# A change to a kernel

A Trainium2 kernel in raw Bass. Each change is traced through the code before it is run; then its result is given, and at the end why.

## The inputs

From the reference program:

~~~python
D_MODEL = 1024
BATCH = 1
SEQ = 512
DEPTH = 2
N_HEADS = 8
HEAD_DIM = 64
ATTN_WIDTH = N_HEADS * HEAD_DIM
CONV_CH = 512
CONV_K = 31
D_FF = 2816
D_PLE = 256
Q_BLOCK = 128
EPS = 1e-6
FFN_RES = 0.5
Q0 = 0
K0 = Q0 + ATTN_WIDTH
V0 = K0 + ATTN_WIDTH
F0 = V0 + ATTN_WIDTH
C0 = F0 + N_HEADS
GA0 = C0 + 2 * CONV_CH
GC0 = GA0 + D_MODEL
IN_COLS = GC0 + D_MODEL
DEPTH_2 = 4
N_MIXERS = 4
N_A = (DEPTH_2 + 3) // 4
N_B = (DEPTH_2 + 2) // 4
N_C = (DEPTH_2 + 1) // 4
N_D = DEPTH_2 // 4
NEG_INF = -1e30
SSM_WIDTH = D_MODEL
SSM_GROUP = 16
SSM_GROUPS = SSM_WIDTH // SSM_GROUP
SSM_STATE = 64
DT_MIN = 1e-3
DT_MAX = 1e-1
SWA_HEADS = D_MODEL // HEAD_DIM
SWA_KV_HEADS = SWA_HEADS // 8
SWA_WIDTH = SWA_HEADS * HEAD_DIM
WINDOW = 128
REL_BUCKETS = 32
REL_MAX_DIST = 128
MLA_HEADS = 16
MLA_NOPE = 64
MLA_ROPE = 32
MLA_V = 64
MLA_KV_RANK = 256
MLA_Q_RANK = 768
MLA_WIDTH = MLA_HEADS * MLA_V
ROPE_BASE = 10000.0
SGU_WIDTH = D_MODEL
SGU_CHUNK = 128
SGU_GROUPS = 16
def setup_inputs(seed=0):
    out = dict(first_inputs(seed))
    for name, value in second_inputs(seed + 1).items():
        if name != "x":
            out[name + "_2"] = value
    return out
def setup_inputs(seed=0):
    import zlib
    import numpy as np
    out = dict(_drawn_inputs(seed))
    spreads = {}
    factors = {}
    for name, (base, spread) in spreads.items():
        noise = np.random.default_rng([zlib.crc32(name.encode()), seed]).standard_normal(out[name].shape)
        drawn = base * np.exp(spread * noise) if base else spread * noise
        out[name] = __import__('jax').numpy.asarray(drawn.astype(out[name].dtype))
    for name, factor in factors.items():
        out[name] = (out[name] * factor).astype(out[name].dtype)
    return out
~~~

## The kernel

This version passes the check below. Parts that the changes do not touch are left out, as marked.

~~~python
import collections
from contextlib import ExitStack, contextmanager
import concourse.bass as bass
import numpy as np
from concourse import mybir
F32 = mybir.dt.float32
F32R = mybir.dt.float32r
BF16 = mybir.dt.bfloat16
I32 = mybir.dt.int32
ALU = mybir.AluOpType
ACT = mybir.ActivationFunctionType
AX = mybir.AxisListType
P = 128
# ... lines 14 to 18 left out
SEQ = 512
D = 1024
DC = D // P
TT = SEQ // P
HEADS, HD = 8, 64
ATTN = HEADS * HD
CONV_CH, CONV_K = 512, 31
CC = CONV_CH // P
FF = 2816
FC = FF // P
PLE = 256
GROUP, GROUPS, STATE = 16, 64, 64
ST = GROUPS * STATE // P
TC = 8
NC = SEQ // TC
SWA_HEADS = 16
WINDOW = 128
MLA_HEADS, NOPE, ROPE, MLA_V = 16, 64, 32, 64
KV_RANK, Q_RANK = 256, 768
QK = NOPE + ROPE
# ... lines 39 to 43 left out
        self.sem = handle
        self.total = 0
    def reserve(self, n):
        base = self.total
        self.total += n
        return base
class Order:
    def __init__(self, handle):
        self.sem = handle
# ... lines 53 to 57 left out
    def next(self):
        self.n += 1
        self.last = (self.sem, self.value())
        return self.sem, 1
# ... lines 62 to 85 left out
        sem = lambda n: Signal(ctx.enter_context(nc.semaphore(n)))
# ... lines 87 to 123 left out
        self.ps = ctx.enter_context(nc.psum_tensor("ps", [P, 8, SEQ], F32))
# ... lines 125 to 136 left out
class Gemm(Step):
    needs = ()
# ... lines 139 to 236 left out
    def tensor(self, e):
        m = self.m
        assert self.root is None or self.iters == 1
        for sem, value in self.needs:
            e.wait_ge(sem, value)
        with repeat(e, self.iters) as i:
            for t, n, j, a in self.walk():
# ... lines 244 to 247 left out
                H, L = t.rhs
                for x, (src, k, k0) in enumerate(t.units):
# ... lines 250 to 262 left out
                    for c in range(k):
                        last = x == len(t.units) - 1 and c == k - 1
                        mm = e.matmul(out, m.WL[:, s, c, 0:t.cols], H[:, k0 + c, :], start=False, stop=last)
                    mm.then_inc(m.unit_done.sem, 1)
# ... lines 267 to 317 left out
    def frees(self):
        self.m.vec.last = self.freed
        return self.freed[0], 1
    def split(self, e, high, low, src):
        v = self.m.vec
        e.wait_ge(*v.last)
        e.tensor_copy(high, src).then_inc(*v.next())
        e.wait_ge(*v.last)
        self.si += 1
        e.tensor_tensor(low, src, high.bitcast(F32), ALU.subtract).then_inc(*v.gives(self.m.splits.sem, self.s0 + self.i * self.splits_per + self.si))
    def split_gain(self, e, high, low, src, gain):
        v = self.m.vec
        e.wait_ge(*v.last)
        e.tensor_scalar(high, src, gain, None, ALU.mult).then_inc(*v.next())
        e.wait_ge(*v.last)
        self.si += 1
        e.scalar_tensor_tensor(low, src, gain, high.bitcast(F32), ALU.mult, ALU.subtract).then_inc(*v.gives(self.m.splits.sem, self.s0 + self.i * self.splits_per + self.si))
    def square(self, e, src):
        m, v = self.m, self.m.vec
        e.wait_ge(*v.last)
        e.tensor_tensor(m.SQ[:], src, src, ALU.mult).then_inc(*v.next())
# ... lines 339 to 341 left out
    def residual(self, e, i, ps, alpha, gain):
        m = self.m
        x = m.X[:, i, :] if isinstance(i, int) else m.X[:, bass.ds(i, 1), :]
        e.scalar_tensor_tensor(x, ps, alpha, x, ALU.mult, ALU.add).then_inc(*self.frees())
# ... lines 346 to 379 left out
class ChunkRoot(Root):
# ... lines 381 to 384 left out
    def tensor_chunk(self, e, c):
        m = self.m
        e.wait_ge(m.x_squared.sem, self.renorm.r0 + c + 1)
        mm = e.matmul(m.ps[:, 7, :], m.ONES[:], self.renorm.squared(c), start=(c == 0), stop=(c == DC - 1))
        mm.then_inc(m.stat.sem, 1) if c == DC - 1 else mm.then_inc(m.square_used.sem, 1)
# ... lines 390 to 422 left out
class Thread:
# ... lines 424 to 433 left out
    def go(self, engine, e, n=None):
        if engine not in self.begun:
# ... lines 436 to 443 left out
    frees = Gemm.frees
# ... lines 445 to 502 left out
class Flips(Step):
    def __init__(self, m, groups, needs=(), splits=0, squares=0, tiles_out=True):
        self.m, self.groups, self.needs = m, groups, list(needs)
# ... lines 506 to 511 left out
    def tensor(self, e):
        m = self.m
        for sem, value in self.needs:
# ... lines 515 to 520 left out
    def vector(self, e):
        m = self.m
        self.i = self.si = self.qi = 0
        for g, (_, vec) in enumerate(self.groups):
            e.wait_ge(m.flips.sem, self.b + g + 1)
            self.freed = (m.flip_free.sem, self.b + g + 1)
# ... lines 527 to 529 left out
    frees = Gemm.frees
# ... lines 531 to 533 left out
class VectorStep(Step):
    def __init__(self, m, body, asks=(), splits=0, squares=0, root=None, needs=()):
        self.m, self.body, self.asks, self.needs = m, body, list(asks), list(needs)
# ... lines 537 to 552 left out
    def vector(self, e):
# ... lines 554 to 556 left out
        for sem, value in self.needs:
# ... lines 558 to 573 left out
class Renorm(Step):
    def __init__(self, m, gain, next_gain, y):
# ... lines 576 to 581 left out
        self.h0 = m.x_high.reserve(n)
# ... lines 583 to 601 left out
    def vector(self, e):
        m, v = self.m, self.m.vec
        self.root.vector(e)
        def low(c):
            e.wait_ge(m.x_high.sem, self.h0 + c + 1)
# ... lines 607 to 631 left out
class Chunked:
    squared = Renorm.squared
    def __init__(self, m, gain):
# ... lines 635 to 637 left out
        self.h0, self.s0 = m.x_high.reserve(n), m.splits.reserve(n)
# ... lines 639 to 647 left out
    def low(self, e, c):
        if self.gain is not None:
            m, v = self.m, self.m.vec
            e.wait_ge(m.x_new.sem, self.x0 + c + 1)
            e.wait_ge(m.x_high.sem, self.h0 + c + 1)
# ... lines 653 to 664 left out
class Attention(Step):
    def __init__(self, m, buf, heads, q, k, v, out, scale, bias=None, mask=None, sink=None,
                 blocks=lambda n: n + 1, needs=(), splits=0):
        self.m, self.buf, self.heads = m, buf, heads
        self.q, self.k, self.v, self.out, self.scale = q, k, v, out, scale
        self.bias, self.mask, self.sink, self.blocks, self.needs = bias, mask, sink, blocks, list(needs)
        n = heads * TT
# ... lines 672 to 674 left out
        self.h0 = m.head_out.reserve(heads)
# ... lines 676 to 678 left out
    def tensor(self, e):
        m = self.m
        for sem, value in self.needs:
            e.wait_ge(sem, value)
        m.wait_tiles(e, self.t0)
        for x in range(self.n + 3):
            if x < self.n:
                h, n = divmod(x, TT)
# ... lines 687 to 690 left out
                mm = e.matmul(out, self.q(h, n), self.k(h, n), start=True, stop=self.mask is None)
                if self.mask is not None:
                    mm = e.matmul(m.ps[:, 2 + x % 2, kk - P:kk], m.IDENTB[:], self.mask, start=False, stop=True)
                mm.then_inc(m.scored.sem, 1)
            if 2 <= x < self.n + 2:
                a = x - 2
                h, n = divmod(a, TT)
# ... lines 698 to 700 left out
                for j in range(self.blocks(n)):
                    mm = e.transpose(m.ps[:, 4 + a % 2, j * P:(j + 1) * P], self.buf.S[:, a % 3, j * P:(j + 1) * P], m.IDENT[:])
                mm.then_inc(m.flipped.sem, 1)
            if x >= 3:
                a = x - 3
                h, n = divmod(a, TT)
                e.wait_ge(m.turned.sem, self.b + a + 1)
                if n == 0 and self.h0 + h > 1:
                    e.wait_ge(m.head_out.sem, self.h0 + h - 1)
                p0 = HD * (h % 2)
                nb = self.blocks(n)
                for j in range(nb):
                    mm = e.matmul(m.ps[p0:p0 + HD, 6 + h % 2, n * P:(n + 1) * P], self.v(h, n, j),
                                  self.buf.PT[:, a % 2, j * P:(j + 1) * P], start=(j == 0), stop=(j == nb - 1))
                mm.then_inc(m.valued.sem, 1)
    def vector(self, e):
        m, v, B = self.m, self.m.vec, self.buf
        self.i = self.si = 0
        for x in range(self.n + 4):
            if x < self.n:
                h, n = divmod(x, TT)
# ... lines 722 to 757 left out
            if x >= 4 and (x - 4) % TT == TT - 1:
                h = (x - 4) // TT
                e.wait_ge(m.valued.sem, self.b + x - 3)
                p0 = HD * (h % 2)
                self.freed = (m.head_out.sem, self.h0 + h + 1)
                self.out(self, e, h, m.ps[p0:p0 + HD, 6 + h % 2, :], p0)
        e.wait_ge(*v.last)
    def scalar(self, e):
        m, B = self.m, self.buf
        for x in range(self.n + 2):
            if x < self.n:
                h, n = divmod(x, TT)
# ... lines 770 to 774 left out
                src = m.ps[:, 2 + x % 2, 0:kk] if self.bias is None else B.S[:, x % 3, 0:kk]
                if self.sink is not None:
                    e.activation(B.ES[:, c:c + 1], self.sink(h), ACT.Exp, bias=B.NM[:, c:c + 1], scale=self.scale)
                e.activation(B.S[:, x % 3, 0:kk], src, ACT.Exp, bias=B.NM[:, c:c + 1], scale=self.scale,
                             accum_out=B.RS[:, c:c + 1]).then_inc(m.exped.sem, 1)
            if x >= 2:
# ... lines 781 to 783 left out
                if self.b + a > 1:
                    e.wait_ge(m.valued.sem, self.b + a - 1)
                e.activation(B.PT[:, a % 2, 0:kk], m.ps[:, 4 + a % 2, 0:kk], ACT.Copy).then_inc(m.turned.sem, 1)
    split = Gemm.split
    frees = Gemm.frees
class Heads(Thread):
    LAG = 2
    def __init__(self, m, buf, heads, q, k, v, out, add=None, mask=None, blocks=lambda n: n + 1, needs=()):
        super().__init__(m)
        self.buf, self.heads = buf, heads
        self.q, self.k, self.v, self.out, self.add, self.mask = q, k, v, out, add, mask
        self.blocks, self.needs = blocks, list(needs)
        self.n = heads * TT
# ... lines 797 to 804 stand in the diff
    def scores(self, e, s):
        m = self.m
        if self.b + 2 * s > 0:
            e.wait_ge(m.exped.sem, self.b + 2 * s)
        both = [(2 * s + p,) + self.block(2 * s + p) for p in range(2)]
        out = lambda x, n: m.ps[:, 2 + x % 2, 0:self.blocks(n) * P]
        for x, h, n in both:
# ... lines 812 to 819 left out
    def tensor(self, e):
        m, lag = self.m, self.LAG
        for sem, value in self.needs:
            e.wait_ge(sem, value)
        m.wait_tiles(e, self.t0)
        for s in range(self.pairs + lag + 1):
            if s < self.pairs:
                self.scores(e, s)
            if lag <= s < self.pairs + lag:
                for a in (2 * (s - lag), 2 * (s - lag) + 1):
                    h, n = self.block(a)
                    e.wait_ge(m.normed.sem, self.b + a + 1)
                    if self.b + a > 1:
                        e.wait_ge(m.turned.sem, self.b + a - 1)
                    for j in range(self.blocks(n)):
                        mm = e.transpose(m.ps[:, 4 + a % 2, j * P:(j + 1) * P], self.buf.S[:, a % 4, j * P:(j + 1) * P], m.IDENT[:])
                    mm.then_inc(m.flipped.sem, 1)
            if s >= lag + 1:
# ... lines 838 to 849 stand in the diff
            yield
    def vector(self, e):
        m, v, B = self.m, self.m.vec, self.buf
        for s in range(self.pairs + self.LAG + 2):
            if s < self.pairs:
                for x in (2 * s, 2 * s + 1):
                    kk = self.blocks(s % TT) * P
# ... lines 857 to 860 left out
            if 1 <= s <= self.pairs:
# ... lines 862 to 873 left out
            self.heads_out(e, s - self.LAG - 2)
            yield
        e.wait_ge(*v.last)
    def heads_out(self, e, s):
        m = self.m
        if s < 0 or s % TT != TT - 1:
            return
        c = s // TT
        e.wait_ge(m.valued.sem, self.b + 2 * s + 2)
        self.freed = (m.head_out.sem, self.h0 + c + 1)
        self.out(self, e, c, m.ps[:, 6 + c % 2, :])
    def values(self, e, h, n, x):
        pass
    def scalar(self, e):
        m, B = self.m, self.buf
        for s in range(self.pairs + self.LAG):
            if s < self.pairs:
                for x in (2 * s, 2 * s + 1):
                    kk = self.blocks(s % TT) * P
                    c = x % 4
                    e.wait_ge(m.maxed.sem, self.b + x + 1)
# ... lines 895 to 901 left out
    def turned(self, e, s):
        m, B = self.m, self.buf
        if s < 0:
            return
        for a in (2 * s, 2 * s + 1):
            kk = self.blocks(s % TT) * P
            e.wait_ge(m.flipped.sem, self.b + a + 1)
            if self.b + a > 1:
                e.wait_ge(m.valued.sem, self.b + a - 1)
# ... lines 911 to 916 stand in the diff
        self.scale, self.bias, self.sink, self.gate = scale, bias, sink, gate
        self.g0 = m.head_gated.reserve(heads // 2)
    def scores(self, e, s):
        m = self.m
        if self.b + 2 * s > 0:
            e.wait_ge(m.maxed.sem, self.b + 2 * s)
        for x in (2 * s, 2 * s + 1):
            h, n = self.block(x)
            e.matmul(m.ps[:, 2 + x % 2, 0:self.blocks(n) * P], self.q(h, n), self.k(h, n), start=True, stop=True).then_inc(m.scored.sem, 1)
    def vector(self, e):
        m, v, B = self.m, self.m.vec, self.buf
        for s in range(self.pairs + self.LAG + 2):
            if s < self.pairs:
# ... lines 930 to 945 left out
            if 1 <= s <= self.pairs:
# ... lines 947 to 966 left out
            self.heads_out(e, a)
            yield
        e.wait_ge(*v.last)
    def scalar(self, e):
        m, B = self.m, self.buf
        for s in range(self.pairs + self.LAG):
            if s < self.pairs:
# ... lines 974 to 982 left out
            if s < self.pairs and s % TT == 2:
                self.gate(e, s // TT).then_inc(m.head_gated.sem, 1)
            yield
class LatentHeads(Heads):
    def __init__(self, m, *args, turn, to, ready, **kw):
        super().__init__(m, *args, **kw)
# ... lines 989 to 997 left out
    def scores(self, e, s):
# ... lines 999 to 1002 left out
        lo, hi, bank = self.blocks_of(h, n, 2 * s)
# ... lines 1004 to 1007 left out
        super().scores(e, s)
    def values(self, e, h, n, x):
        lo, hi, bank = self.blocks_of(h, n, x)
        if hi > lo:
            e.activation(self.to(h, slice(lo, hi)), bank.rearrange("p (t x) -> p t x", x=P), ACT.Copy)
# ... lines 1013 to 1046 left out
def build(nc, out, a):
    with ExitStack() as ctx:
        m = Machine(nc, ctx)
        sem = lambda n: Signal(ctx.enter_context(nc.semaphore(n)))
# ... lines 1051 to 1053 left out
        m.flipped, m.turned, m.valued, m.head_out = sem("flipped"), sem("turned"), sem("valued"), sem("head_out")
# ... lines 1055 to 1082 left out
        IDENTB = m.IDENTB = sb("IDENTB", [P, P], BF16)
        MASKF = sb("MASKF", [P, P])
        MASKB = sb("MASKB", [P, P], BF16)
        PICK = sb("PICK", [P, HEADS], F32R)
        BFC = sb("BFC", [HEADS, 2])
        B = Buf()
        B.MX, B.NM, B.RS, B.RI, B.ES = [sb(n, [P, 4]) for n in ("MX", "NM", "RSUM", "RINV", "ESINK")]
# ... lines 1090 to 1101 left out
        with ExitStack() as ph:
            G = sb("G", [P, 2 * DC, SEQ], F32, ph)
            Y = sb("Y", [P, CC, SEQ], F32, ph)
            with ExitStack() as sub:
                YP = sb("YP", [P, CC, SEQ], F32, sub)
                QKV = sb("QKV", [P, 3 * CC, SEQ], F32, sub)
                CA = sb("CA", [P, CC, SEQ + CONV_K - 1], F32, sub)
                V = sb("V", [P, TT, ATTN], F32, sub)
                B.S, B.PT = sb("S", [P, 4, SEQ], F32, sub), sb("PT", [P, 2, SEQ], F32, sub)
# ... lines 1111 to 1116 left out
        with ExitStack() as ph:
            UF, ZG = sb("UF", [P, DC, SEQ], F32, ph), sb("ZG", [P, DC, SEQ], F32, ph)
            with ExitStack() as sub:
                U2 = sb("U2", [P, ST, 2, NC], F32, sub)
                MT = sb("MT", [P, 2, 2 * 4, P], F32, sub)
                BB, CC_ = sb("BB", [P, 2, ST, GROUP], F32, sub), sb("CC_", [P, 2, ST, GROUP], F32, sub)
# ... lines 1123 to 1126 left out
                KONST = sb("KONST", [P, 4 + GROUP], F32, sub)
# ... lines 1128 to 1141 left out
        with ExitStack() as ph:
            QB, ZB = sb("QB", [P, DC, SEQ], F32, ph), sb("ZB", [P, DC, SEQ], F32, ph)
# ... lines 1144 to 1157 left out
        with ExitStack() as ph:
            ZC = sb("ZC", [P, DC, SEQ], F32, ph)
            YC = sb("YC", [P, DC, SEQ], F32, ph)
            QM = YC
            U2H, U2L = sb("U2H", [P, DC, SEQ], F32R, ph), sb("U2L", [P, DC, SEQ], F32R, ph)
            KM = sb("KM", [P, DC, SEQ], F32, ph)
# ... lines 1164 to 1181 left out
        add = steps.append
        n_stage = [col["_g"], col["_0"] - col["_g"], col["_1"] - col["_0"], 2 * ST, CONV_K * CC, CONV_K * CC]
        rates = 3
        class Start(Step):
            def tensor(self, e):
                e.sem_inc(m.unit_done.sem, 1)
            def columns(self, e, q):
                cols = slice(q * 2 * P, (q + 1) * 2 * P)
# ... lines 1190 to 1203 left out
            def gpsimd(self, e):
                e.sem_inc(m.low_ready.sem, RAW_SLOTS)
                r = n_stage[0]
                for s, n in enumerate(n_stage):
# ... lines 1208 to 1210 left out
                    while done < n:
                        arg, first = rows[r]
                        k = 1
                        while done + k < n and rows[r + k] == (arg, first + k):
                            k += 1
                        if arg.startswith("conv_w"):
                            src = a["conv_w"][int(arg[-1])].rearrange("j (c p) -> (j c) p", p=P)
                        elif arg == "lam_re" or arg == "lam_im":
                            src = a[f"a_{arg}_2"][0].rearrange("(t g) s -> t (g s)", g=2)
                        elif arg == "log_dt":
# ... lines 1221 to 1224 left out
                        else:
                            src = a[arg]
                            if len(src.shape) == 1:
                                src = src.rearrange("(r p) -> r p", p=P)
                            else:
                                src = src.rearrange("l (r p) -> (l r) p", p=P)
                        e.dma_start(STAGE[done:done + k, s, :], src[first:first + k, :]).then_inc(param_in[s], 16)
# ... lines 1232 to 1244 left out
        def flip_params(s):
# ... lines 1246 to 1251 left out
            def vec(g, e, bank):
                e.tensor_copy(PV[:, lo:lo + n], bank[:, 0:n]).then_inc(*g.frees())
# ... lines 1254 to 1295 left out
        class IntakeRoot(ChunkRoot):
            def __init__(self, m, intake):
                super().__init__(m, intake.st)
                self.intake = intake
            def tensor_chunk(self, e, c):
                super().tensor_chunk(e, c)
# ... lines 1302 to 1310 left out
        class First(Gemm):
# ... lines 1312 to 1317 left out
            def vector_tail(self, e, i, n):
                if n == 0:
# ... lines 1320 to 1322 left out
                    for part in range(4):
                        e.tensor_copy(PICK[32 * part:32 * part + 32, :], m.IDENT[0:32, 0:HEADS]).then_inc(*m.vec.next())
# ... lines 1325 to 1332 left out
        def ffn(l, w_in, w_out, next_gain, kind=Gemm):
            nonlocal u_ready
            wi, wo = chunks(w_in[l]), chunks(w_out[l])
            def pair_of_tiles(first):
                tiles = []
                for p in range(2):
                    def b_vec(g, e, i, ps, p=p):
                        v = m.vec
                        e.tensor_tensor(m.T[:], ps, m.R[:], ALU.mult).then_inc(*g.frees())
# ... lines 1342 to 1344 left out
                        g.split(e, at(HH, i * 2 + (first * 2 + p)), at(HL, i * 2 + (first * 2 + p)), m.T2[:])
                    for half in range(2):
                        src = lambda i, o=half * FF + first * 2 * P + p * P: wi[:, :, bass.ds(i * 2 * P + o, P)]
                        tiles.append(Tile([(src, DC, 0)], U,
# ... lines 1349 to 1367 left out
        def mixer(l):
# ... lines 1369 to 1371 left out
            C0 = F0 + HEADS
            GA0 = C0 + 2 * CONV_CH
            v = m.vec
            UNIT = RAW_SLOTS
            FL, FE = m.PRE[0:HEADS, 0, :], m.PRE[0:HEADS, 1, :]
# ... lines 1377 to 1382 left out
            for c in range(CC):
                def first_half(g, e, i, ps, c=c):
                    e.wait_ge(*v.last)
                    e.tensor_tensor(m.T[:], ps, m.R[:], ALU.mult).then_inc(*g.frees())
                    e.wait_ge(m.act_out.sem, g.a)
                    e.wait_ge(*v.last)
                    dst = CA[:, c, CONV_K - 1:]
                    e.tensor_tensor(dst, m.T[:], m.FUN[:, (g.a0 + c) % 2, :], ALU.mult).then_inc(*v.next())
# ... lines 1391 to 1395 left out
            DVE_TAPS = CONV_K - 2 * UNIT
            SIDE = CONV_K - DVE_TAPS
# ... lines 1398 to 1403 left out
            def product(k):
                return (m.T[:], m.T2[:], m.FUN[:, 0, :], m.FUN[:, 1, :])[k % 4]
            class Conv(Thread):
                ahead = 1
                def __init__(self, m):
                    super().__init__(m)
                    self.p0, self.a0 = m.tap_product.reserve(CC * SIDE), m.tap_sum.reserve(CC * (SIDE - 1))
# ... lines 1411 to 1417 stand in the diff
                            e.wait_ge(*v.last)
# ... lines 1419 to 1425 stand in the diff
                                yield
                    self.close(e, CC - 1)
                def close(self, e, i):
                    y = Y[:, i, :]
                    e.wait_ge(m.tap_sum.sem, self.a0 + (i + 1) * (SIDE - 1))
                    e.wait_ge(*v.last)
                    e.tensor_tensor(y, y, YP[:, i, :], ALU.add).then_inc(*v.next())
                    self.square(e, y)
                def scalar(self, e):
                    e.wait_ge(m.vec_mark.sem, glu_mark)
                    for i in range(CC):
                        for k in range(SIDE):
                            j = DVE_TAPS + k
                            if k > 0 and self.a0 + i * (SIDE - 1) + max(k - 4, 0) > 0:
                                e.wait_ge(m.tap_sum.sem, self.a0 + i * (SIDE - 1) + max(k - 4, 0))
                            dst = product(k) if k > 0 else YP[:, i, :]
                            e.activation(dst, CA[:, i, j:j + SEQ], ACT.Copy, scale=gcol(f"conv_w{l}", i + j * CC)).then_inc(m.tap_product.sem, 1)
# ... lines 1443 to 1453 left out
            N_DVE, N_ACT, N_POOL = CC * (DVE_TAPS + 1), CC * SIDE, CC * (SIDE - 1)
            def conv_part_of(tiles_, of=29):
                return conv, {"vector": N_DVE * tiles_ // of, "scalar": N_ACT * tiles_ // of, "gpsimd": N_POOL * tiles_ // of}
            def keep(dst, scale):
                def vec(g, e, i, ps):
                    if scale == 1.0:
                        e.tensor_tensor(dst, ps, m.R[:], ALU.mult).then_inc(*g.frees())
                    else:
                        e.scalar_tensor_tensor(dst, ps, scale, m.R[:], ALU.mult, ALU.mult).then_inc(*g.frees())
                return vec
            tiles = [Tile([(lambda i, c=c: w[:, :, V0 + c * P:V0 + (c + 1) * P], DC, 0)], U, vec=keep(QKV[:, 2 * CC + c, :], 1.0)) for c in range(CC)]
            tiles.append(Tile([(lambda i: w[:, :, F0:C0], DC, 0)], U, cols=HEADS,
                              vec=lambda g, e, i, ps: e.tensor_tensor(FL, ps, m.R[0:HEADS, :], ALU.mult).then_inc(*g.frees())))
            add(Woven(m, tiles, [conv_part_of(5)], rhs_ready=u_ready))
            class Prepare(Thread):
                def __init__(self, m):
                    super().__init__(m)
# ... lines 1471 to 1473 left out
                def tensor(self, e):
                    m.wait_tiles(e, self.t0)
                    for t in range(TT):
# ... lines 1477 to 1479 left out
                        for c in range(CC):
                            ins = e.transpose(bank[:, c * P:(c + 1) * P], QKV[:, 2 * CC + c, t * P:(t + 1) * P], m.IDENT[:])
# ... lines 1482 to 1492 left out
                def vector(self, e):
# ... lines 1494 to 1507 left out
                    e.tensor_tensor_scan(FE, m.ONES[0:HEADS, 0:1].to_broadcast([HEADS, SEQ]), FL, 0.0,
# ... lines 1509 to 1511 left out
                    for p0 in (0, HD):
                        e.tensor_scalar(CUM2[p0:p0 + HEADS, :], FE, -1.0, None, ALU.mult).then_inc(*v.next())
                    e.wait_ge(*v.last)
                    for p0 in (0, HD):
                        ins = e.scalar_tensor_tensor(CUM2[p0 + 32:p0 + 32 + HEADS, :], FE, -1.0, CUM2[0:HEADS, :].bitcast(F32),
# ... lines 1517 to 1523 left out
                    e.tensor_copy(V[:, t, :], m.ps[:, 4 + (self.b + t) % 2, :]).then_inc(*v.gives(m.flip_free.sem, self.b + t + 1))
            prep = Prepare(m)
            tiles = [Tile([(lambda i, c=c: w[:, :, c * P:(c + 1) * P], DC, 0)], U, vec=keep(QKV[:, c, :], HD ** -0.5 if c < CC else 1.0))
                     for c in (0, CC, 1, CC + 1, 2, CC + 2, 3, CC + 3)]
            add(Woven(m, tiles, [conv_part_of(8), (prep, {"tensor": TT, "vector": 8, "scalar": 8})], rhs_ready=u_ready))
            add(Rest(prep))
            def head(buf_chunk, h, sl):
# ... lines 1531 to 1539 stand in the diff
                        needs=[(m.flip_free.sem, m.flips.total), (m.decayed.sem, m.decayed.total)])
            def stay(c):
                return lambda g, e, i, ps: e.tensor_tensor(G[:, c, :], ps, m.R[:], ALU.mult).then_inc(*g.frees())
            n_att = att.pairs + Heads.LAG
            add(Woven(m, [Tile([(lambda i, c=c: w[:, :, GA0 + c * P:GA0 + (c + 1) * P], DC, 0)], U, vec=stay(c)) for c in range(2 * DC)],
                      [conv_part_of(17), (att, {"tensor": n_att, "vector": n_att, "scalar": n_att})], rhs_ready=u_ready))
            gates_done = m.tiles
            gated0 = m.gated.reserve(4)
            s_att = m.splits.reserve(CC)
            class Between(Rest):
                def halves(self, e, c):
                    e.wait_ge(*v.last)
                    e.tensor_copy(m.UH[:, c, :], QKV[:, 2 * CC + c, :]).then_inc(*v.next())
                    e.wait_ge(*v.last)
                    e.tensor_tensor(m.UL[:, c, :], QKV[:, 2 * CC + c, :], m.UH[:, c, :].bitcast(F32),
                                    ALU.subtract).then_inc(*v.gives(m.splits.sem, s_att + c + 1))
                def scalar(self, e):
                    conv.go("scalar", e)
                    att.go("scalar", e)
                def vector(self, e):
                    att.go("vector", e, 1)
                    for c in range(CC - 1):
                        self.halves(e, c)
                    att.go("vector", e)
                    self.halves(e, CC - 1)
            add(Between(att))
            add(Rest(conv))
            class ConvOut(Thread):
                def __init__(self, m):
                    super().__init__(m)
# ... lines 1570 to 1575 left out
                def scalar(self, e):
                    self.root.scalar(e)
                    yield
                    for c in range(CC):
                        e.wait_ge(m.ask.sem, self.a0 + c + 1)
                        e.activation(Y[:, c, :], Y[:, c, :], ACT.Silu).then_inc(m.answer.sem, 1)
                        yield
                def vector(self, e):
                    self.root.vector(e)
                    yield
                    for c in range(CC):
                        e.scalar_tensor_tensor(Y[:, c, :], Y[:, c, :], gcol("g_conv", c + l * CC), m.R[:], ALU.mult,
# ... lines 1588 to 1590 left out
                    for c in range(CC):
                        e.wait_ge(m.answer.sem, self.k0 + c + 1)
                        self.split(e, m.UH[:, CC + c, :], m.UL[:, CC + c, :], Y[:, c, :])
# ... lines 1594 to 1596 left out
            def attn_part(c):
                def f(g, e, i, ps):
                    e.wait_ge(m.gated.sem, gated0 + c // 4 + 1)
                    e.tensor_tensor(G[:, c, :], ps, G[:, c, :], ALU.mult).then_inc(*g.frees())
                return f
            def conv_part(c):
                def f(g, e, i, ps):
                    e.wait_ge(m.gated.sem, gated0 + 2 + c // 4 + 1)
                    e.wait_ge(*v.last)
                    e.tensor_tensor(m.T2[:], ps, G[:, DC + c, :], ALU.mult).then_inc(*g.frees())
# ... lines 1607 to 1609 left out
                return f
            class Attended(Woven):
                def scalar_tail(self, e, i, n):
                    if n < 4:
                        if n == 0:
                            m.wait_tiles(e, gates_done)
                        e.activation(G[:, 4 * n:4 * n + 4, :], G[:, 4 * n:4 * n + 4, :], ACT.Sigmoid).then_inc(m.gated.sem, 1)
# ... lines 1617 to 1623 stand in the diff
                      rhs_ready=co.s0 - CC, splits=DC)
            add(mg)
            wo = chunks(a["w_out"][l])
            g2 = Gemm(m, 2, [Tile([(lambda i, c=c: wo[:, :, bass.ds(i * UNIT * P + c * P, P)], DC, 0)], (MH, ML),
                                  vec=lambda g, e, i, ps, c=c: g.residual(e, i * UNIT + c, ps, 1.0, gcol("g_ff2", i * UNIT + c + l * DC)))
                             for c in range(UNIT)], vec_per_iter=8, rhs_ready=mg.s0, splits=UNIT, squares=UNIT)
            add(g2)
            u_ready = g2.s0
        def ple(l):
# ... lines 1633 to 1635 left out
            def flip_p(c):
# ... lines 1637 to 1641 left out
                def vec(g, e, bank):
                    e.wait_ge(*v.last)
                    e.tensor_copy(m.T[:], bank).then_inc(*g.frees())
# ... lines 1645 to 1683 left out
            def proj(c):
                def f(g, e, i, ps):
                    e.wait_ge(m.act_out.sem, gates)
                    e.wait_ge(*v.last)
                    e.tensor_tensor(m.T[:], ps, G[:, c, :], ALU.mult).then_inc(*g.frees())
# ... lines 1689 to 1720 left out
        class Load(Step):
            def __init__(self, pairs, extra=(), on_sync=False):
                self.pairs, self.on_sync = pairs, on_sync
# ... lines 1724 to 1730 left out
            def issue(self, e):
                for sem, value in self.need:
                    e.wait_ge(sem, value)
                for dst, src, sem in self.pairs:
                    e.dma_start(dst, src).then_inc(sem, 16)
# ... lines 1736 to 1741 left out
        def scaled(dst):
            def vec(g, e, i, ps):
                e.tensor_tensor(dst(i), ps, m.R[:], ALU.mult).then_inc(*g.frees())
            return vec
        def by_four(w, first, n, vec=None, act=None, rhs=U, pre=None, kind=Gemm, **kw):
            if kw.get("root") is not None:
                if "squares" in kw:
                    kw["squares"] *= n // 4
                return kind(m, 1, [Tile([(lambda i, c=c: w[:, :, first + c * P:first + (c + 1) * P], DC, 0)], rhs,
                                        vec=vec and vec(c), act=act and act(c), pre=pre and pre(c)) for c in range(n)], **kw)
            return Gemm(m, n // 4, [Tile([(lambda i, c=c: w[:, :, bass.ds(i * 4 * P + (first + c * P), P)], DC, 0)], rhs,
                                         vec=vec and vec(c), act=act and act(c), pre=pre and pre(c)) for c in range(4)], **kw)
        class OutGemm(Gemm):
            def __init__(self, m, tiles, **kw):
                super().__init__(m, 1, tiles, squares=DC - 1, **kw)
# ... lines 1757 to 1766 left out
        def out_gemm(w, y, rhs, ready, needs=()):
            def vec(c):
                def f(g, e, i, ps):
                    e.wait_ge(m.y_squared.sem, g.y0 + c + 1)
                    e.tensor_copy(y[:, c, :], ps).then_inc(*g.frees())
# ... lines 1772 to 1777 left out
            g.needs = list(needs)
            add(g)
            m.out_gemm = g
        def s5_load():
            BRAW = [BRAW_[:, n, :].rearrange("p (t h) -> p t h", h=GROUP) for n in range(2)]
            CRAW = [CRAW_[:, n, :].rearrange("p (c x s) -> p c x s", x=2, s=STATE) for n in range(2)]
            pairs = [(KONST[:], a["c_konst"], s5_in)]
            for n, part in enumerate(("re", "im")):
                for x in range(2):
                    pairs.append((CRAW[n][:, :, x, :], a[f"a_c_{part}_2"][0].rearrange("(c g) h s -> (g h) c s", c=DC), s5_in))
            for n, part in enumerate(("re", "im")):
                pairs.append((BRAW[n], a[f"a_b_{part}_2"][0].rearrange("(t g) s h -> (g s) t h", g=2), s5_in))
            return Load(pairs), (BRAW, CRAW, 16 * len(pairs))
        def s5_params(raw):
# ... lines 1792 to 1794 left out
            S = lambda n: SP_[:, n, :]
# ... lines 1796 to 1807 left out
            def times(e, re, im, x, y, t1, t2):
                e.tensor_tensor(re, x[0], y[0], ALU.mult).then_inc(*v.next())
                e.tensor_tensor(t1, x[1], y[1], ALU.mult).then_inc(*v.next())
                first = v.last
# ... lines 1812 to 1814 left out
                e.wait_ge(*first)
# ... lines 1816 to 1820 left out
            class Params(Thread):
                ahead = 1
                def __init__(self, m):
                    super().__init__(m)
# ... lines 1825 to 1832 left out
                def tensor(self, e):
                    e.wait_ge(s5_in, raw_in)
                    for g in range(4):
                        n, c0 = divmod(g, 2)
# ... lines 1837 to 1859 left out
                def outputs(self, e, g):
# ... lines 1861 to 1863 left out
                    for x in range(2):
                        r = slice(HD * x, HD * x + HD)
                        dst = CC_[r, n, 16 * c0:16 * c0 + 16, :]
# ... lines 1867 to 1962 left out
        def s5():
# ... lines 1964 to 1970 left out
            class Chunks(Thread):
# ... lines 1972 to 1976 left out
                def sync(self, e):
# ... lines 1978 to 1980 left out
                    def load_u(c):
                        e.wait_ge(u_stored, 16 * (c + 1))
                        for r in range(TC):
                            src = u_dram[c].rearrange("(g h) (s c) -> s h g c", h=GROUP, s=TC)[TC - 1 - r]
                            e.dma_start(U2[GROUP * r:GROUP * (r + 1), 4 * c:4 * c + 4, :, :].rearrange("p t g c -> p (t g) c"), src).then_inc(u2_in[c], 16)
# ... lines 1986 to 1988 left out
                    def load_mix(k):
# ... lines 1990 to 1992 left out
                        for r in range(TC):
                            src = k_dram[k].rearrange("(g h) x -> h g x", h=GROUP)[:, :, 0:GROUP * (r + 1)]
                            e.dma_start(MT[GROUP * r:GROUP * (r + 1), k % 2, :, GROUP * (TC - 1 - r):P], src).then_inc(mix_in_[k % 2], 16)
                    def store_y(x):
# ... lines 1997 to 2001 left out
                        for s in range(TC):
                            dst = y_dram[x].rearrange("(g h) (s c) -> s h g c", h=GROUP, s=TC)[s]
                            src = U2[GROUP * s:GROUP * (s + 1), 4 * x:4 * x + 4, :, :].rearrange("p t g c -> p (t g) c")
                            e.dma_start(dst, src).then_inc(y_stored, 16)
# ... lines 2006 to 2211 left out
            def staged(c):
                def f(g, e, i, ps):
# ... lines 2214 to 2216 left out
                    e.tensor_tensor(stage(c).rearrange("p (s c) -> p s c", s=TC), by_step(ps), by_step(m.R[:]), ALU.mult).then_inc(*g.frees())
# ... lines 2218 to 2223 left out
            add(Woven(m, [Tile([(lambda i, c=c: w[:, :, D + c * P:D + (c + 1) * P], DC, 0)], U,
                               vec=lambda g, e, i, ps, c=c: e.tensor_tensor(ZG[:, c, :], ps, m.R[:], ALU.mult).then_inc(*g.frees()))
# ... lines 2226 to 2272 left out
            def rel_vec(g, e, bank):
                e.wait_ge(*v.last)
                e.tensor_scalar(BROW[:], bank[0:SWA_HEADS, 0:3 * P], 8.0, None, ALU.mult).then_inc(*g.frees())
# ... lines 2276 to 2305 left out
        def gated_heads(z, high, low):
            def f(g, e, c, ps):
# ... lines 2308 to 2312 left out
                e.tensor_tensor(low[:, c, :], m.T[:], high[:, c, :].bitcast(F32), ALU.subtract).then_inc(*g.frees())
            return f
        def swa():
# ... lines 2316 to 2327 left out
            fl = Flips(m, [(turn_values, lambda g, e, bank: e.tensor_copy(VB[:], bank.rearrange("p (t x) -> p t x", x=P)).then_inc(*g.frees()))],
                       needs=[(bias_out.sem, bias_out.total)])
# ... lines 2330 to 2351 left out
            first = lambda n: max(n - 1, 0) * P
            rows_ = lambda h: slice(HD * (h % 2), HD * (h % 2) + HD)
            nb = lambda n: 1 if n == 0 else 2
            att = SinkHeads(m, B2, SWA_HEADS, q=lambda h, n: QB[rows_(h), h // 2, n * P:(n + 1) * P],
# ... lines 2356 to 2358 left out
                            sink=lambda h: SINK[:, h:h + 1], gate=silu, blocks=nb, needs=[(m.flip_free.sem, m.flips.total)])
# ... lines 2360 to 2364 left out
            out_gemm(chunks(a["b_w_out_2"][0]), YB, (ZH, QL), m.splits.total - DC, needs=[(m.head_out.sem, m.head_out.total)])
        def mla():
# ... lines 2367 to 2377 left out
            def latent(c, gain):
                def f(g, e, i, ps):
                    e.wait_ge(*v.last)
                    e.tensor_tensor(m.T[:], ps, m.R[:], ALU.mult).then_inc(*g.frees())
# ... lines 2382 to 2391 left out
            def rope_k(g, e, i, ps):
# ... lines 2393 to 2396 left out
                e.tensor_tensor(m.T2[top, :], ps[ROPE:2 * ROPE, :], RT[swp, :], ALU.mult).then_inc(*g.frees())
# ... lines 2398 to 2420 left out
            def query(h):
                def f(g, e, i, ps):
# ... lines 2423 to 2425 left out
                    e.tensor_tensor(m.T2[top, :], ps[swp, :], RT[swp, :], ALU.mult).then_inc(*g.frees())
# ... lines 2427 to 2430 left out
            def key_value(h):
                def f(g, e, i, ps):
# ... lines 2433 to 2435 left out
                    e.tensor_tensor(VT(h // 2 % 4)[r, :], ps[NOPE:2 * NOPE, :], RK[NOPE:2 * NOPE, :], ALU.mult).then_inc(*g.frees())
# ... lines 2437 to 2446 left out
            pairs = MLA_HEADS // 2
            tiles0 = m.tiles
            add(Gemm(m, 1, [key_tile(0), query_tile(0), query_tile(1), key_tile(1)], rhs_ready=gq.s0))
            att = LatentHeads(m, B3, MLA_HEADS, q=lambda h, n: QM[0:QK, h % 8, n * P:(n + 1) * P], k=lambda h, n: KM[0:QK, h % 8, 0:(n + 1) * P],
# ... lines 2451 to 2457 left out
            out_gemm(chunks(a["c_w_out_2"][0]), YC, U, m.splits.total - DC, needs=[(m.head_out.sem, m.head_out.total)])
        def sgu():
# ... lines 2460 to 2527 left out
            def flip_w(g0):
# ... lines 2529 to 2533 left out
                return pe, lambda s, e, bank: e.tensor_tensor(
                    WT[:, g0:g0 + 4, :], bank.rearrange("p (g t) -> p g t", t=P), TRI[:].unsqueeze(1).to_broadcast([P, 4, P]), ALU.mult).then_inc(*s.frees())
            def flip_v(t, c0):
# ... lines 2537 to 2541 left out
                return pe, lambda s, e, bank: e.tensor_copy(VTOK[:, t, c0 * P:(c0 + 4) * P], bank).then_inc(*s.frees())
            class Turns(Thread):
# ... lines 2544 to 2557 left out
                def vector(self, e):
                    n = 0
                    yield
                    for group in self.groups:
                        if group is not None:
                            e.wait_ge(m.flips.sem, self.b + n + 1)
                            self.freed = (m.flip_free.sem, self.b + n + 1)
# ... lines 2565 to 2575 left out
            def mix(c):
# ... lines 2577 to 2584 left out
                def vec(s, e, bank):
                    e.wait_ge(*v.last)
                    e.tensor_tensor(m.T[:], bank, UG[:, c, :], ALU.mult).then_inc(*s.frees())
                    s.split(e, m.UH[:, c, :], m.UL[:, c, :], m.T[:])
                return pe, vec
            mx = Flips(m, [mix(c) for c in range(DC)], needs=[(m.flip_free.sem, m.flips.total)], splits=DC)
# ... lines 2591 to 2598 left out
            def last_vec(c):
                def f(g, e, i, ps):
# ... lines 2601 to 2606 left out
                    e.tensor_tensor(m.SS[:], m.SS[:], square(c), ALU.add).then_inc(*g.frees())
# ... lines 2608 to 2666 left out
        s5_in, swa_in, mla_in, sgu_in, skewed = [ctx.enter_context(nc.semaphore(n)) for n in ("s5_in", "swa_in", "mla_in", "sgu_in", "skewed")]
# ... lines 2668 to 2674 left out
        u_dram = nc.dram_tensor("u_dram", [DC, P, SEQ], F32, kind="Internal").ap()
        y_dram = nc.dram_tensor("y_dram", [DC, P, SEQ], F32, kind="Internal").ap()
        k_dram = nc.dram_tensor("k_dram", [DC, P, P], F32, kind="Internal").ap()
        skew = nc.dram_tensor("skew", [SWA_HEADS, 3 * P], F32, kind="Internal").ap()
        bias_turned, bias_out = [Signal(ctx.enter_context(nc.semaphore(n))) for n in ("bias_turned", "bias_out")]
# ... lines 2680 to 2754 left out
~~~

## The check

Each version is built for the chip and then run in the instruction-level simulator with its race detector on. The run must end, and the outputs must be finite and agree with the reference within bounds. A version can fail by a data race, a semaphore race, a deadlock, NaN or inf, wrong values, a read of memory that it has not written, or a refusal by the build. The simulator fills memory that was never written with NaN and refuses most reads of bytes that still belong to an earlier tile. The race detector takes semaphore waits and drains, with what follows from them, as order. Queue order serves between TensorE's matmuls and transposes, except in the row-tile case below; on another engine it does not order a compute instruction's write after an earlier compute instruction's read, whatever the distance. It also counts as data races, when nothing orders them, two engines on one PSUM bank and 32-partition quadrant, reads included; two matmuls from different row tiles of one tiling mode into one bank and quadrant; and two Pool instructions in which different Q7 cores both read or both write the same 16 partitions, the cores being counted from each operand's start partition. A wait on an engine's compute instruction covers its earlier compute instructions. Most reads of SBUF or PSUM bytes last written under another tensor's name are refused, padding included.

## Change 1, to the kernel above

~~~diff
--- before.py
+++ after.py
@@ -797,8 +797,14 @@
         self.pairs = self.n // 2
         self.b = m.scored.reserve(self.n)
         assert self.b % 2 == 0
-        self.h0 = m.head_out.reserve(heads // 2)
+        self.h0 = m.head_out.reserve(self.leaves * heads // 2)
         self.t0 = m.tiles
+    leaves = 1
+    def value_bank(self, c):
+        return 6 + c % 2
+    def wait_values_left(self, e, h, n):
+        if n == 0 and self.h0 + h // 2 > 1:
+            e.wait_ge(self.m.head_out.sem, self.h0 + h // 2 - 1)
     def block(self, x):
         s, p = divmod(x, 2)
         return 2 * (s // TT) + p, s % TT
@@ -838,12 +844,11 @@
                 a = 2 * (s - lag - 1)
                 e.wait_ge(m.turned.sem, self.b + a + 2)
                 h, n = self.block(a)
-                if n == 0 and self.h0 + h // 2 > 1:
-                    e.wait_ge(m.head_out.sem, self.h0 + h // 2 - 1)
+                self.wait_values_left(e, h, n)
                 nb = self.blocks(n)
                 for j in range(nb):
                     for p in range(2):
-                        mm = e.matmul(m.ps[HD * p:HD * p + HD, 6 + h // 2 % 2, n * P:(n + 1) * P], self.v(h + p, n, j),
+                        mm = e.matmul(m.ps[HD * p:HD * p + HD, self.value_bank(h // 2), n * P:(n + 1) * P], self.v(h + p, n, j),
                                       self.buf.PT[:, p, j * P:(j + 1) * P], start=(j == 0), stop=(j == nb - 1))
                         if j == nb - 1:
                             mm.then_inc(m.valued.sem, 1)
@@ -911,6 +916,21 @@
             e.activation(B.PT[:, a % 2, 0:kk], m.ps[:, 4 + a % 2, 0:kk], ACT.Copy).then_inc(m.turned.sem, 1)
     split = Gemm.split
     frees = Gemm.frees
+class QuarterHeads(Heads):
+    leaves = TT
+    def value_bank(self, c):
+        return 6
+    def wait_values_left(self, e, h, n):
+        before = self.h0 + h // 2 * TT + n + 1 - TT
+        if before > 0:
+            e.wait_ge(self.m.head_out.sem, before)
+    def heads_out(self, e, s):
+        if s < 0:
+            return
+        c, n = divmod(s, TT)
+        e.wait_ge(self.m.valued.sem, self.b + 2 * s + 2)
+        self.freed = (self.m.head_out.sem, self.h0 + s + 1)
+        self.out(self, e, c, n, self.m.ps[:, 6, n * P:(n + 1) * P])
 class SinkHeads(Heads):
     def __init__(self, m, buf, heads, q, k, v, out, scale, bias, sink, gate, blocks, needs=()):
         super().__init__(m, buf, heads, q, k, v, out, blocks=blocks, needs=needs)
@@ -1411,7 +1431,7 @@
                     self.q0 = m.squares.reserve(CC)
                 def vector(self, e):
                     for i in range(CC):
-                        y = Y[:, i, :]
+                        y = m.ps[:, 7, :]
                         for j in range(DVE_TAPS):
                             src = CA[:, i, j:j + SEQ]
                             wj = gcol(f"conv_w{l}", i + j * CC)
@@ -1419,7 +1439,8 @@
                             if j == 0:
                                 e.tensor_scalar(y, src, wj, gcol("conv_b", i + l * CC), ALU.mult, ALU.add).then_inc(*v.next())
                             else:
-                                e.scalar_tensor_tensor(y, src, wj, y, ALU.mult, ALU.add).then_inc(*v.next())
+                                dst = Y[:, i, :] if j == DVE_TAPS - 1 else y
+                                e.scalar_tensor_tensor(dst, src, wj, y, ALU.mult, ALU.add).then_inc(*v.next())
                             yield
                             if i > 0 and j == DVE_TAPS // 2:
                                 self.close(e, i - 1)
@@ -1531,9 +1552,9 @@
                 p0 = HD * (h % 2)
                 return QKV[p0:p0 + HD, buf_chunk + h // 2, sl]
             half_of = lambda h: slice(HD * (h % 2), HD * (h % 2) + HD)
-            def out_heads(g, e, c, ps):
-                e.tensor_copy(QKV[:, 2 * CC + c, :], ps).then_inc(*g.frees())
-            att = Heads(m, B, HEADS, q=lambda h, n: head(0, h, slice(n * P, (n + 1) * P)),
+            def out_heads(g, e, c, n, ps):
+                e.tensor_copy(QKV[:, 2 * CC + c, n * P:(n + 1) * P], ps).then_inc(*g.frees())
+            att = QuarterHeads(m, B, HEADS, q=lambda h, n: head(0, h, slice(n * P, (n + 1) * P)),
                         k=lambda h, n: head(CC, h, slice(0, (n + 1) * P)),
                         v=lambda h, n, j: V[:, j, h * HD:(h + 1) * HD], out=out_heads,
                         add=lambda h, n: (PICK[half_of(h), h:h + 1].to_broadcast([HD, P]), CUM2[half_of(h), 0:(n + 1) * P]), mask=MASKB[:],
@@ -1617,7 +1638,7 @@
                     super().scalar_tail(e, i, n)
             first = Attended(m, [Tile([(lambda i, c=c: wa[:, :, c * P:(c + 1) * P], CC, 0)], U, vec=attn_part(c)) for c in range(DC)],
                           [(co, {"tensor": 16, "scalar": 10, "vector": 8})], rhs_ready=s_att)
-            first.needs = [(m.head_out.sem, att.h0 + HEADS // 2)]
+            first.needs = [(m.head_out.sem, att.h0 + TT * HEADS // 2)]
             add(first)
             add(Rest(co))
             mg = Gemm(m, 1, [Tile([(lambda i, c=c: wc[:, :, c * P:(c + 1) * P], CC, CC)], U, vec=conv_part(c)) for c in range(DC)],
~~~

### Trace

1. Hunks in the diff's order.
 - `Heads.__init__`: `head_out` reserves `self.leaves * heads // 2`. The new `value_bank` and `wait_values_left` hold the old expressions.
 - `Heads.tensor`: the value matmuls use these two methods.
 - `QuarterHeads`: `leaves = TT` (4), every value in bank 6, a wait on `head_out` per quarter, and an output copy per 128-column quarter.
 - `Conv.vector`: the running sum `y` becomes `m.ps[:, 7, :]`; the last tap writes `Y[:, i, :]`.
 - `mixer`: `out_heads` takes `n` and copies 128 columns into `QKV`; `att` becomes a `QuarterHeads`.
 - `first.needs` waits for `att.h0 + TT * HEADS // 2`.

2. Counts of `head_out`. For the mixer, heads = 8, so 4*8//2 = 16 counts are reserved. `n = 32` and `pairs = 16`, so `heads_out` runs for s = 0..15 and increments 16 times in all, to h0+16. `first.needs` asks for h0 + 4*8//2 = h0+16. The numbers agree. `SinkHeads` and `LatentHeads` inherit `leaves = 1` and the old expressions, and start from an h0 moved by the larger reservation. A first wait for h0 - 1 there is covered by increments already made. The counts close.

3. `Between`. Vector has pairs + LAG + 2 = 20 loop trips, and the `Woven` step advances 16+2 = 18. `att.go("vector", e, 1)` runs trip 18, whose output is quarter 14. `halves(0..2)` read chunks 0..2, whose last quarter is 11, copied at trip 15. The remaining trip 19 copies quarter 15, and then `halves(3)` runs. `halves` begins with `e.wait_ge(*v.last)`, and `frees` sets `vec.last` to the copy's `head_out` value, so the copy has landed. This closes.

4. Operands of the conv change. The first tap's `tensor_scalar` writes fp32 to PSUM from SBUF. Later taps read `src` in SBUF and `y` in PSUM, which is one PSUM tensor input. The Trainium skill's PSUM page allows VectorE one such input and 4-byte writes. Each tensor operand starts at partition 0. Legal.

5. Is the conv sum ordered with itself? Tap j reads and rewrites bank 7 after `e.wait_ge(*v.last)`, printed just before the `if j == 0`. The last tap writes `Y[:, i, :]`, and chunk i+1's first tap overwrites bank 7 after waiting on `v.last`. `close(e, i - 1)` reads `Y[:, i-1, :]`, complete since the previous chunk. So the move keeps the data flow intact.

6. Does another engine use bank 7 while the conv runs? `ChunkRoot.tensor_chunk` writes bank 7, but belongs to other steps. `Prepare` uses banks 4 and 5, the scores banks 2 and 3, the transposes 4 and 5, and the values now only bank 6. `ConvOut` has a root that follows `Rest(conv)`; its bank and waits are left out. The banks of `Gemm`'s units are left out too. The printed lines show no clash in bank 7.

7. Does a quarter get overwritten before it is copied? For pair index u = 4c + n, `before = h0 + 4c + n + 1 - 4 = h0 + u - 3`.
 - u = 0..3 with h0 = 0: before = -3..0, so no wait; no earlier data exists.
 - u = 4 (c = 1, n = 0): waits for 1, so copy 0 of the same columns has finished.
 - u = 9: waits for 6, so copies 0..5 have finished, 5 being the same quarter.
 - u = 15: waits for 12, copies 0..11.
 The same columns are protected.

8. Are different columns of bank 6 enough? The value matmul writes `m.ps[HD * p:HD * p + HD, 6, n * P:(n + 1) * P]` for p = 0, 1, which is all four quadrants of bank 6. The copy reads `self.m.ps[:, 6, n * P:(n + 1) * P]`, again all four quadrants of bank 6. The skill's PSUM page says that a collision is by bank × quadrant, disjoint columns included. The question is thus whether copy u-1 or u-2 on VectorE is ordered with value write u on TensorE.

9. The TensorE side, for u = 5. `Heads.tensor` writes values with a = 2*(s - lag - 1), so u = 5 comes at s = 8. Waits met there:
 - `scores(8)`: `exped >= b+16`, exps of pairs 0..7.
 - transposes of pair 6: `normed >= b+14` at most.
 - values: `turned >= b+12`, and `head_out >= h0+2`, copies 0 and 1.
 Exps of pair 7 need VectorE's maxima of trip 7. Norms of pair 6 belong to trip 7, in the block `if 1 <= s <= self.pairs`, which stands before `self.heads_out(e, s - self.LAG - 2)`. Trip 7's copy is number 3 and trip 8's is number 4. Through these waits TensorE is sure only that VectorE has reached the norm part of trip 7, that is, copies up to 2 of trip 6. Copies 3 and 4 are not covered.

10. The VectorE side. Copy 4 waits for `valued >= b + 2*4 + 2` = b+10, the values of pairs 0..4. It does not wait for pair 5's values, which raise `valued` to b+12. Trip 8's maxima, before that copy, use scores of pair 8, and TensorE issues those scores before pair 5's values, so they order nothing after those values. The norms belong to the exps of pair 7. Copy 3 waits for b+8 only.
 So once pair 4's values complete, copy 4 may read columns 0..127 of bank 6 while TensorE writes columns 128..255 of bank 6 for pair 5. Neither waits for the other. ScalarE's `turned` waits add only `flipped` and an older `valued`.

11. First and last trips. The first exposed pair is copy 0 (trip 4) against value write 1 (TensorE trip 4): `before` = h0 - 2, met without copy 0. At the end, copy 14 against write 15 has the wait h0+12, which covers copies 0..11 only. In the version before, the chunk copied out sat in bank 6 + c%2 while the next chunk went to the other bank, and two chunks back was waited for; that separation goes with `return 6`.

12. Weighing. The counts, the conv's accumulator and the operands close on the printed lines; left-out lines hide part of bank 7's other users. The unordered copy and value write in bank 6 recur for almost every pair on every schedule and meet the race detector's bank × quadrant rule. The data values themselves would be right, since columns are disjoint. The forecast is a PSUM bank conflict reported as a data race during the first mixer attention.

Verdict before the run: it fails with a data race (chance of passing: 5 in 100).

### Result

The version failed with a data race.

~~~text
PsumBankConflict: PSUM bank conflict (core 0): DVE READ(ps) and the earlier PE WRITE(ps) both use PSUM bank 6, partitions 0-31, and nothing orders them: the earlier instruction is PE instruction #2313 and engine DVE is only synchronized with PE instructions through #2304.
Prior Instruction I-13714 :  PE Matmult out=[dt.float32@ps_set+3200:[[4096, 64], [1, 128]]] in=[dt.float32@PT_set+128:[[1024, 128], [1, 128]], dt.float32@V_set+512:[[2048, 128], [1, 64]]] start_tensor_calc=False stop_tensor_calc=True tile_size=(128, 64) tile_position=(0, 0)  update:S[valued]++1
Current Instruction I-6696 : DVE TensorCopy wait:S[valued]>=2 out=[dt.float32@QKV_set+4096:[[6144, 128], [1, 128]]] in=[dt.float32@ps_set+3072:[[4096, 128], [1, 128]]]  update:S[head_out]++1
~~~

## Trying a fix

Steps 8 and 11 found this: copy 0 (DVE, `valued` >= 2, offset 3072) against PE's value write 1 (#2313, offset 3200), both in bank 6, DVE having synchronized with PE only through #2304. Value write u must wait for copy u-1, count `h0 + u`.

~~~diff
--- before.py
+++ after.py
@@ -922,5 +922,5 @@
         return 6
     def wait_values_left(self, e, h, n):
-        before = self.h0 + h // 2 * TT + n + 1 - TT
+        before = self.h0 + h // 2 * TT + n
         if before > 0:
             e.wait_ge(self.m.head_out.sem, before)
~~~

Copy u waits for values u, and values u+1 now wait for copy u, so bank 6 alternates strictly. The new risk is deadlock: value write u in TensorE trip u+3 waits for VectorE trip u+3, whose maxima need scores already issued in that TensorE trip. No cycle shows there, but the left-out `Woven` pacing could add one. A hidden bank 7 clash with a root, in left-out lines, weighs too. Chance of passing: 80 in 100.

The patched version deadlocked.

~~~text
DeadlockException: Deadlock detected!
simulate(): machine quiescent with 38 timeline(s) still parked — deadlock:
  core 0 I-14367: parked on DeviceAcquire { device: Engine { engine: PE, component: WAIT_STAGE }, role: OTHER, parts: DeviceParts { mask: 65535, mode: 0 } }
  core 0 I-14367: parked on SemWait { wait: SyncWait { sync_type: semaphore, id: 127, ant_name: Some("head_out"), wait_mode: sem_ge_imm, wait_value: Some(13), wait_reg: None }, receive_overhead_ns: 29 }
  core 0 I-14368: parked on DeviceAcquire { device: Engine { engine: PE, component: WAIT_STAGE }, role: OTHER, parts: DeviceParts { mask: 65535, mode: 0 } }
  core 0 I-14369: parked on DeviceAcquire { device: Engine { engine: PE, component: WAIT_STAGE }, role: OTHER, parts: DeviceParts { mask: 65535, mode: 0 } }
[cut]
~~~

### A second try, on top of the first

The bank conflict no longer shows; the first patch fell short because its wait closes a cycle. PE is parked on `head_out` >= 13: value write 13, TensorE trip 16, waits for copy 12, VectorE trip 16. Before the patch TensorE trip 16 needed only VectorE trip 15's norms. What holds VectorE is cut from the message; likely `Conv.close`, waiting through `tap_sum` for a ScalarE product that stands behind `turned` of pair 14, which waits for value write 13. The order between write u and copy u-1 must stay, so copy u-1 has to come one VectorE trip earlier. Then TensorE trip s needs VectorE only through trip s-1, as before. Copy s-3 in VectorE trip s waits for TensorE trip s, whose `turned` comes from ScalarE trip s-1.

~~~diff
--- before.py
+++ after.py
@@ -926,5 +926,6 @@
             e.wait_ge(self.m.head_out.sem, before)
     def heads_out(self, e, s):
-        if s < 0:
+        s += 1
+        if not 0 <= s < self.pairs:
             return
         c, n = divmod(s, TT)
~~~

Copies 0 to 15 now fall in VectorE trips 3 to 18, still 16 counts, and copy 15 precedes every `halves`. Value write u waits for copy u-1 in the trip before, so bank 6 stays ordered. The new risk is VectorE trips 16 and 17 waiting for values of the same TensorE trips under the left-out `Woven` pacing; a hidden bank 7 clash is the other. Both look less likely than success. Chance of passing: 77 in 100.

The patched version passed the check.

The run confirms that writes in bank 6 are now ordered without a cycle; the patched version was not run on a chip. The two patches together cure the fault, and give up the overlap of copy u-1 with value write u. That `Conv.close` held VectorE is a guess at left-out lines, and so is the place of `turned` and of the norms in their trips; the pass proves neither. The moved copy was not tested without the first patch.

## Why change 1 failed

The rule that decides the case is in the Trainium skill's PSUM page: two engines must be ordered per bank and quadrant, and disjoint columns do not help. Before change 1, `6 + h // 2 % 2` kept a copied chunk and the next one in different banks.

The deadlock adds a rule: a wait must not ask for a step that can itself depend on the waiter's later work.

On a chip, accesses that overlap in time can collide and return wrong data.

The trace in hindsight. Steps 8 to 10 decided it, and step 11 named the very pair in the message. The recount agrees: h0 - 2 for write 1, h0 + 2 for write 5, `valued` b+10 for copy 4, h0+12 for write 15.

Step 12 is false where it says "The data values themselves would be right, since columns are disjoint": the PSUM page measured that colliding reads mostly return wrong data, at disjoint columns of one bank included.

Step 6 rested on left-out lines for the other users of bank 7. The patched version leaves the conv's sum there and passes, which settles that doubt for the simulator only. Step 3 took the meaning of `go` from its arguments, its body being left out. The trace named no second fault in change 1, and the runs showed none: the deadlock came with the first patch.

To carry over. When a change gives up a double-buffered PSUM bank and drains it by column slices, check that each copy is ordered with the matmuls writing the other columns of that bank in the quadrants that the copy reads, since waits that guard only the reuse of a slice leave the bank's other slices unordered. Then check that the added wait closes no cycle through the other engines.
